# A change to a kernel

A Trainium2 kernel in Tile for eight cores. Each change is traced through the code before it is run; then its result is given, and at the end why.

## The inputs

From the reference program:

~~~python
D_MODEL = 1024
BATCH = 1
SEQ = 1024
DEPTH = 2
GRID_W = 64
N_EVEN = (DEPTH + 1) // 2
N_ODD = DEPTH // 2
EPS = 1e-6
DA_HEADS = 4
DA_HEAD_DIM = 64
DA_WIDTH = DA_HEADS * 2 * DA_HEAD_DIM
Q_BLOCK = 128
T5_BUCKETS = 32
T5_MAX_DIST = 128
LRU_WIDTH = D_MODEL // 2
LRU_BLOCKS = 8
LRU_BLOCK = LRU_WIDTH // LRU_BLOCKS
CONV_W = 4
CONV_PAD = (2, 1)
LRU_C = 8.0
EVEN_IN = 4 * DA_WIDTH + 2 * LRU_WIDTH
EVEN_MIX = DA_WIDTH + LRU_WIDTH
NA_HEADS = 16
NA_HEAD_DIM = 64
NA_WIDTH = NA_HEADS * NA_HEAD_DIM
NA_WIN_R = 8
NA_WIN_C = 16
ODD_IN = 4 * NA_WIDTH
kernel_name = "hybrid_diffattn_rglru_natten_encoder"
_drawn_inputs = setup_float32
def setup_float32(seed: int = 0) -> dict:
    key = jax.random.key(0)
    ks = jax.random.split(key, 24)
    f32 = jnp.float32
    D = D_MODEL
    nrm = lambda k, shape, s: jax.random.normal(k, shape, f32) * s
    a0 = jax.random.uniform(ks[16], (N_EVEN, 2, LRU_WIDTH), f32, 0.9, 0.999)
    p0 = a0 ** (1.0 / LRU_C)
    lru_lambda = jnp.log(p0) - jnp.log1p(-p0)
    return {
        "x": nrm(ks[0], (BATCH, SEQ, D), 1.0),
        "c": nrm(ks[1], (BATCH, D), 1.0),
        "ada_w": nrm(ks[2], (DEPTH, D, 3 * D), 0.5 * D ** -0.5),
        "ada_b": nrm(ks[3], (DEPTH, 3 * D), 0.01),
        "norm_g": 1.0 + nrm(ks[4], (DEPTH, D), 0.02),
        "final_g": 1.0 + nrm(ks[5], (D,), 0.02),
        "t5_table": nrm(ks[6], (DA_HEADS, T5_BUCKETS), 0.5),
        "even_w_in": nrm(ks[7], (N_EVEN, D, EVEN_IN), D ** -0.5),
        "even_w_out": nrm(ks[8], (N_EVEN, EVEN_MIX, D), EVEN_MIX ** -0.5),
        "da_lam": nrm(ks[9], (N_EVEN, 4, DA_HEAD_DIM), 0.1),
        "da_subln_g": 1.0 + nrm(ks[10], (N_EVEN, 2 * DA_HEAD_DIM), 0.02),
        "lru_conv_w": nrm(ks[11], (N_EVEN, CONV_W, LRU_WIDTH), CONV_W ** -0.5),
        "lru_conv_b": nrm(ks[12], (N_EVEN, LRU_WIDTH), 0.01),
        "lru_w_a": nrm(ks[13], (N_EVEN, 2, LRU_BLOCKS, LRU_BLOCK, LRU_BLOCK), LRU_BLOCK ** -0.5),
        "lru_b_a": nrm(ks[14], (N_EVEN, 2, LRU_WIDTH), 0.01),
        "lru_w_x": nrm(ks[15], (N_EVEN, 2, LRU_BLOCKS, LRU_BLOCK, LRU_BLOCK), LRU_BLOCK ** -0.5),
        "lru_b_x": nrm(ks[17], (N_EVEN, 2, LRU_WIDTH), 0.01),
        "lru_lambda": lru_lambda,
        "odd_w_in": nrm(ks[18], (N_ODD, D, ODD_IN), D ** -0.5),
        "odd_w_out": nrm(ks[19], (N_ODD, NA_WIDTH, D), NA_WIDTH ** -0.5),
        "na_rpb": nrm(ks[20], (N_ODD, NA_HEADS, 2 * NA_WIN_R - 1, 2 * NA_WIN_C - 1), 0.3),
    }
def setup_float32(seed=0):
    import zlib
    import numpy as np
    out = dict(_drawn_inputs(seed))
    spreads = {}
    factors = {'norm_g': 5.652,
     't5_table': 6.088,
     'da_lam': 8.0,
     'da_subln_g': 8.0,
     'lru_conv_b': 4.292,
     'lru_b_a': 8.0,
     'lru_b_x': 8.0,
     'na_rpb': 7.455}
    for name, (base, spread) in spreads.items():
        noise = np.random.default_rng([zlib.crc32(name.encode()), seed]).standard_normal(out[name].shape)
        drawn = base * np.exp(spread * noise) if base else spread * noise
        out[name] = __import__('jax').numpy.asarray(drawn.astype(out[name].dtype))
    for name, factor in factors.items():
        out[name] = (out[name] * factor).astype(out[name].dtype)
    return out
def setup_inputs():
    return {k: jnp.asarray(v).astype(jnp.bfloat16) for k, v in setup_float32(0).items()}
~~~

## The kernel

This version passes the check below. Parts that the changes do not touch are left out, as marked.

~~~python
import numpy as np
import ml_dtypes
import concourse.bass as bass
from concourse import mybir
from concourse.libnrt import PhysicalAddress
from concourse.replica_groups import get_dma_mask_from_physical, logical_to_physical_core_id
BF = mybir.dt.bfloat16
HF = mybir.dt.float16
F32 = mybir.dt.float32
A = mybir.AluOpType
AF = mybir.ActivationFunctionType
X = mybir.AxisListType.X
ALL = ("core_a", "core_b", "hbm")
GROUPS = [list(range(8))]
EPS = 1e-6
NEG = -1.0e30
def input_shard_spec():
    return {
        "x": (None, ALL, None),
        "ada_w": (None, None, ALL),
        "ada_b": (None, ALL),
        "lru_conv_w": (None, None, ALL),
# ... lines 23 to 29 left out
def _bucket(rel):
    nb, max_exact = 16, 8
    n = np.abs(rel)
    nf = np.maximum(n, 1).astype(np.float32)
    large = max_exact + (
        np.log(nf / np.float32(max_exact)) / np.float32(np.log(128 / max_exact)) * np.float32(nb - max_exact)
    ).astype(np.int32)
    large = np.minimum(large, nb - 1)
    return np.where(rel > 0, nb, 0) + np.where(n < max_exact, n, large)
# ... lines 39 to 60 left out
def kernel(tc, ins, outs):
    _body(tc, ins, outs, None)
def _body(tc, ins, outs, dbg):
    nc = tc.nc
    with (
        tc.sbuf_pool(name="sb", bufs=1) as sb,
        tc.sbuf_pool(name="wk", bufs=2) as wk,
        tc.psum_pool(name="ps", bufs=2) as ps,
        tc.tile_pool(name="dr", bufs=1, space=bass.MemoryType.DRAM) as dr,
    ):
        E = mybir.EngineType
        with tc.manual_schedule(engines={E.PE, E.Activation}):
            _emit(tc, nc, ins, outs, sb, wk, ps, dr, dbg or (lambda *a: None))
def _emit(tc, nc, ins, outs, sb, wk, ps, dr, dbg):
# ... lines 75 to 78 left out
    SYNC = mybir.DependencyInfo(mybir.DependencyClass.Sync, mybir.DependencyReason.DATA)
    def pp(shape, dt=F32, name="pp"):
        return ps.tile(shape, dt, name=name, tag="pp", bufs=2)
    def ps2(shape, dt=F32, name="S"):
        return ps.tile(shape, dt, name=name, tag="S", bufs=2)
    def ps1(shape, dt=F32, name="PT"):
        return ps.tile(shape, dt, name=name, tag="PT", bufs=2)
    def load(out, in_, gate=None, eng=None):
        d = (eng or nc.sync).dma_start(out=out, in_=in_)
        if gate is not None:
            tc.add_manual_dep(d.ins, gate.ins.name, SYNC)
        return d
    def warm(n):
        w = ps1([128, 512], name="warm")
        for _ in range(n):
            nc.tensor.matmul(w[:], lhsT=onesb[:], rhs=xrow[:, 0:512], start=True, stop=True)
    nc.scalar.preload_act_table_set("exp_and_others")
    xrow = sb.tile([128, 1024], BF, name="xrow")
    load(xrow[:], ins["x"][0])
    vra = sb.tile([30, 128], BF, name="vra")
    vrb = sb.tile([10, 128], BF, name="vrb")
    nc.vector.memset(vrb[:], 0.0)
    wab = sb.tile([128, 2, 128], BF, name="wab")
    nc.vector.memset(wab[:], 0.0)
    load(vra[0:8, :], ins["c"][0].rearrange("(r f) -> r f", f=128), eng=nc.scalar)
    pk = sb.tile([128, 256], HF, name="pk")
# ... lines 105 to 107 left out
    ada0 = sb.tile([128, 8, 384], BF, name="ada0", tag="ada0")
# ... lines 109 to 113 left out
    dalam = sb.tile([128, 4, 64], BF, name="dalam")
# ... lines 115 to 123 left out
    W0 = sb.tile([128, 8, 640], BF, name="W0", tag="W0")
    win0 = ins["even_w_in"][0].rearrange("(k p) (j c) -> p k j c", p=128, c=512)
    def load_w0(j, gate=None):
        load(W0[:, :, j * 128:(j + 1) * 128], win0[:, :, j, bass.ds(h_sp * 128, 128)], gate)
    t5c = sb.tile([32, 1], BF, name="t5c")
    onehot = sb.tile([32, 2048], BF, name="onehot", tag="oh")
# ... lines 130 to 134 left out
    mhalf = sb.tile([128, 8], F32, name="mhalf")
    nc.vector.memset(mhalf[:], -0.5)
    ones = sb.tile([128, 128], HF, name="ones")
    nc.vector.memset(ones[:], 1.0)
    onesb = sb.tile([128, 128], BF, name="onesb")
    nc.vector.memset(onesb[:], 1.0)
    cst = sb.tile([128, 3], F32, name="cst")
# ... lines 142 to 144 left out
    xpad = sb.tile([64, 1027], HF, name="xpad")
    nc.vector.memset(xpad[:, 0:2], 0.0)
    nc.vector.memset(xpad[:, 1026:1027], 0.0)
    RP = 768
    rz = sb.tile([2, RP], BF, name="rz")
    nc.vector.memset(rz[:], 0.0)
    def rstd_col(ssq, n, cols, name):
        ms = wk.tile([128, cols], F32, name=name + "_ms", tag="rs_ms")
        nc.vector.tensor_scalar(ms[:], ssq, 1.0 / n, EPS, A.mult, A.add)
        r = wk.tile([128, cols], F32, name=name, tag="rs_r")
        nc.gpsimd.tensor_tensor(r[:], ms[:], mhalf[:, 0:cols], A.pow)
        return r
    junk = sb.tile([128, 1024], BF, name="junk")
    identb = sb.tile([128, 128], BF, name="identb")
    nc.vector.tensor_copy(identb[:], ident)
    ssq0 = wk.tile([128, 2], F32, name="ssq0")
# ... lines 161 to 165 left out
    junk2 = sb.tile([128, 512], BF, name="junk2")
    nc.vector.tensor_tensor_reduce(junk2[:], xrow[:, 512:1024], xrow[:, 512:1024], 1.0, 0.0, A.mult, A.add,
                                   accum_out=ssq0[:, 1:2])
    sst = wk.tile([128, 1], F32, name="sst")
# ... lines 170 to 173 left out
    vc = sb.tile([128, 30], F32, name="vc")
    nc.vector.tensor_copy(vc[:], pv[:])
    th = wk.tile([128, 8], F32, name="th")
    nc.scalar.activation(th[:], vc[:, 0:8], AF.Tanh, scale=0.5)
    xh = sb.tile([128, 1024], HF, name="xh", tag="xh")
    for q in range(2):
        nc.vector.tensor_scalar(xh[:, q * 512:(q + 1) * 512], xrow[:, q * 512:(q + 1) * 512], r0[:], None, A.mult)
    cact = sb.tile([128, 8, 2], BF, name="cact")
    def c_act():
        nc.vector.scalar_tensor_tensor(th[:], th[:], 1.0, vc[:, 0:8], A.add, A.mult)
        nc.vector.tensor_scalar(th[:], th[:], 0.5, None, A.mult)
        nc.vector.tensor_copy(cact[:, :, 0], th[:])
        nc.vector.tensor_tensor(cact[:, :, 1], th[:], cact[:, :, 0], A.subtract)
    def mods_mm(l, ada):
        pm = (pp if l == 0 else ps1)([128, 3, 2], name="pm")
        for b in range(3):
            for k in range(8):
                nc.tensor.matmul(pm[:, b, :], lhsT=ada[:, k, b * 128:(b + 1) * 128], rhs=cact[:, k, :],
                                 start=(k == 0), stop=(k == 7))
        mod = sb.tile([128, 3], F32, name=f"mod{l}")
        nc.vector.tensor_tensor(mod[:], pm[:, :, 0], vc[:, 24 + 3 * l:27 + 3 * l], A.add)
        nc.vector.tensor_tensor(mod[:], pm[:, :, 1], mod[:], A.add)
        return mod
    def amul_of(l, modall):
        mf = modall[:].rearrange("p a b -> p (a b)")
        amul = sb.tile([128, 8], F32, name=f"amul{l}")
        nc.vector.scalar_tensor_tensor(amul[:], mf[:, 8:16], 1.0, vc[:, 8 + 8 * l:16 + 8 * l], A.add, A.mult)
        return mf, amul
    hs0 = sb.tile([128, 2, 8, 64], HF, name="hs0", tag="hs")
    hT = sb.tile([128, 2, 8, 512], HF, name="hT", tag="hbuf")
    modall0 = sb.tile([128, 8, 3], F32, name="modall0")
    with tc.collective(replica_groups=GROUPS, shared_outs=[hT[:], modall0[:]], sems=3) as cc:
        xps = []
        for q in range(2):
            xp = pp([128, 4, 128], HF, name="xhT")
            for k in range(4):
                kk = 4 * q + k
                nc.tensor.transpose(xp[:, k, :], xh[:, kk * 128:(kk + 1) * 128], ident)
            xps.append(xp)
        for c in range(2):
            for q in range(2):
                dst = hs0[:, c, 4 * q:4 * q + 4, :].rearrange("p k (r t) -> p k r t", r=2)
                src = xps[q][:].rearrange("p k (r c t) -> p c k r t", r=2, c=2)[:, c]
                if q == 0:
                    sent = nc.vector.tensor_copy(dst, src)
                else:
                    nc.scalar.copy(dst, src)
        c_act()
        def bc(c):
            return cc.remote_dma_broadcast_einops(hT[:, c], hs0[:, c].rearrange("p k t -> p (k t)"), remote_sem=cc.sems[c],
                                                  repeat="R p f -> S p R f")
        incs = [bc(0)]
        mod0 = mods_mm(0, ada0)
        inc2 = cc.remote_dma_broadcast_einops(modall0[:], mod0[:], remote_sem=cc.sems[2], repeat="R p f -> S p R f")
        incs.append(bc(1))
        cc.wait_inc(cc.sems[0], incs[0], acquire=[hT[:, 0]])
        cc.wait_inc(cc.sems[2], inc2, acquire=[modall0[:]])
        cc.wait_inc(cc.sems[1], incs[1], acquire=[hT[:, 1]])
    load_w0(0, sent)
    load_w0(3, sent)
    for d in range(2):
        sl = slice(d * 64, (d + 1) * 64)
        load(wab[sl, 0, sl], ins["lru_w_a"][0, d, 0])
        load(wab[sl, 1, sl], ins["lru_w_x"][0, d, 0])
    pvb = ps1([128, 10], BF, name="pvb")
    nc.tensor.transpose(pvb[:], vrb[:], identb[0:10, 0:10])
    vb = sb.tile([128, 10], F32, name="vb")
    nc.vector.tensor_copy(vb[:], pvb[:])
    ls = wk.tile([128, 2], F32, name="ls")
    for d in range(2):
        nc.vector.tensor_tensor_reduce(junk[:, 0:64], dalam[:, 2 * d, :], dalam[:, 2 * d + 1, :], 1.0, 0.0, A.mult, A.add,
                                       accum_out=ls[:, d:d + 1])
    hb = sb.tile([128, 2], F32, name="hb")
    nc.vector.tensor_scalar(hb[:], vb[:, 7:9], 0.5, None, A.mult)
    subl = sb.tile([128, 1], F32, name="subl")
    nc.vector.tensor_scalar(subl[:], vb[:, 0:1], 0.4, None, A.mult)
    dw = sb.tile([64, 4, 64], HF, name="dw")
# ... lines 251 to 253 left out
    le = wk.tile([128, 2], F32, name="le")
    nc.scalar.activation(le[:], ls[:], AF.Exp)
    spa = wk.tile([128, 1], F32, name="spa")
    nc.vector.tensor_scalar(spa[:], vb[:, 9:10], -1.0, None, A.mult)
    nc.vector.tensor_tensor(spa[:], spa[:], vb[:, 9:10], A.min)
    spt = wk.tile([128, 1], F32, name="spt")
    nc.scalar.activation(spt[:], spa[:], AF.Exp)
    spl = wk.tile([128, 1], F32, name="spl")
    nc.scalar.activation(spl[:], spt[:], AF.Ln, bias=cst[:, 0:1])
    nc.scalar.preload_act_table_set("exp_and_others")
    neglam = sb.tile([128, 1], F32, name="neglam")
    nc.vector.scalar_tensor_tensor(neglam[:], le[:, 1:2], -0.2, le[:, 0:1], A.add, A.subtract)
    spm = wk.tile([128, 1], F32, name="spm")
    nc.vector.tensor_scalar(spm[:], vb[:, 9:10], 0.0, None, A.min)
    sp4 = sb.tile([128, 2], F32, name="sp4")
# ... lines 269 to 272 left out
    for q in range(16):
        nc.tensor.matmul(pt5[:, q:q + 1], lhsT=onehot[:, q::16], rhs=t5c[:], start=True, stop=True)
    trow = sb.tile([128, 16], BF, name="trow")
    nc.vector.tensor_copy(trow[:], pt5[:])
    td = dr.tile([1, 2112], BF, name="td")
    load(td[0:1, bass.ds(m_sp * 64, 2048)].rearrange("o (p q) -> (o p) q", q=16), trow[:])
    xTp = ps2([128, 8, 128], BF, name="xTp")
    for k in range(8):
        nc.tensor.transpose(xTp[:, k, :], xrow[:, k * 128:(k + 1) * 128], identb[:])
    xT = sb.tile([128, 8, 128], BF, name="xT")
# ... lines 283 to 286 left out
    def affine(c):
        for k in range(8):
            t = hT[:, c, :, k * 64:(k + 1) * 64]
            aff.append(nc.vector.tensor_scalar(t, t, amul0[:, k:k + 1], mf0[:, k:k + 1], A.mult, A.add))
    def proj(c, wsl, tag=pp):
        p = tag([128, 512], name="pj")
        for k in range(8):
            nc.tensor.matmul(p[:].rearrange("p (r t) -> p r t", t=64), lhsT=W0[:, k, wsl],
                             rhs=hT[:, c, :, k * 64:(k + 1) * 64], start=(k == 0), stop=(k == 7))
        return p
    pid_pe = nc.tensor.partition_id()
    m_pe = pid_pe % 2
    hTm = hT[:].rearrange("p c r (k m t) -> p c r k m t", m=2, t=32)
    def proj_m(c, wsl, tag=pp):
        p = tag([128, 256], name="pj")
        for k in range(8):
            nc.tensor.matmul(p[:].rearrange("p (r t) -> p r t", t=32), lhsT=W0[:, k, wsl],
                             rhs=hTm[:, c, :, k, bass.ds(m_pe, 1), :], start=(k == 0), stop=(k == 7))
        return p
    kT = sb.tile([128, 16, 2, 32], HF, name="kT")
    vT = sb.tile([128, 16, 2, 32], HF, name="vT")
    qT = sb.tile([128, 4, 128], HF, name="qT")
    sga = sb.tile([128, 512], HF, name="sga")
    tga = sb.tile([128, 512], F32, name="tga", tag="tga")
    sgb = sb.tile([128, 16, 2, 32], HF, name="sgb")
    tgb = sb.tile([128, 16, 2, 32], F32, name="tgb", tag="ta")
    def proj_k(c):
        p = proj(c, slice(128, 256))
        nc.scalar.copy(kT[:, :, c, :], p[:].rearrange("p (r t) -> p r t", t=32))
    def proj_v(c):
        p = proj(c, slice(256, 384))
        nc.scalar.copy(vT[:, :, c, :], p[:].rearrange("p (r t) -> p r t", t=32))
    def proj_q(c):
        p = proj_m(c, slice(0, 128))
        nc.vector.tensor_scalar(qT[:, 2 * c:2 * c + 2, ::-1], p[:].rearrange("p (b i) -> p b i", i=128), 0.125, None, A.mult)
    def proj_ga(c):
        sl = slice(c * 256, (c + 1) * 256)
        p = proj_m(c, slice(384, 512))
        nc.scalar.activation(tga[:, sl], p[:], AF.Tanh, scale=0.5)
        nc.vector.scalar_tensor_tensor(sga[:, sl], tga[:, sl], 1.0, p[:], A.add, A.mult)
    def proj_xg(c):
        p = proj(c, slice(512, 640))
        pr = p[:].rearrange("p (r t) -> p r t", t=32)
        nc.vector.tensor_copy(xpad[:, 2:1026].rearrange("p (r c t) -> p r c t", c=2, t=32)[:, :, c, :], pr[0:64])
        nc.scalar.activation(tgb[64:128, :, c, :], pr[64:128], AF.Tanh, scale=0.5)
        nc.vector.scalar_tensor_tensor(sgb[64:128, :, c, :], tgb[64:128, :, c, :], 1.0, pr[64:128], A.add, A.mult)
    st = {}
    def att_S(b):
        tiles = []
        for mm in range(2):
            S = ps2([128, 1024])
            lo, hi = mm * 64, (mm + 1) * 64
            for n in range(2):
                nc.tensor.matmul(S[:, n * 512:(n + 1) * 512], lhsT=qT[lo:hi, b, :],
                                 rhs=kT[lo:hi].rearrange("p a b c -> p (a b c)")[:, n * 512:(n + 1) * 512],
                                 start=True, stop=True)
            tiles.append(S)
        st[b] = dict(S=tiles, nS=[], nmx=[], P=[], sm=[], D=[])
        for mm in range(2):
            nS = wk.tile([128, 1024], F32, name="nS", tag="nS")
            nmx = wk.tile([128, 1], F32, name="nmx", tag="nmx", bufs=6)
            x0 = 544 - 512 * (b % 2) - 32 * (b // 2)
            nc.vector.tensor_tensor_reduce(nS[:], tiles[mm][:], G[:, x0:x0 + 1024], -1.0, 3.0e38, A.add, A.min,
                                           accum_out=nmx[:])
            st[b]["nS"].append(nS)
            st[b]["nmx"].append(nmx)
    def att_exp(b, mm):
        P = wk.tile([128, 1024], HF, name="P", tag="P", bufs=4)
        sm = wk.tile([128, 1], F32, name="sm", tag="sm", bufs=6)
        nc.scalar.activation(P[:], st[b]["nS"][mm][:], AF.Exp, bias=st[b]["nmx"][mm][:], scale=-1.0, accum_out=sm[:])
        rr = wk.tile([128, 1], F32, name="rr", tag="rr", bufs=6)
        dv = nc.vector.reciprocal(rr[:], sm[:])
        D = wk.tile([128, 128], HF, name="D", tag="D", bufs=6)
        eng = nc.vector if b < 2 else nc.gpsimd
        if mm == 0:
            eng.tensor_scalar(D[:], flip, rr[:], None, A.mult)
        else:
            eng.tensor_scalar(D[:], flip, rr[:], neglam[:], A.mult, A.mult)
        st[b]["P"].append(P)
        st[b]["D"].append(D)
        return dv
    def att_PT(b):
        PT = wk.tile([128, 8, 128], HF, name="PTs", tag="PTs", bufs=3)
        for q in range(2):
            pt = ps1([128, 4, 128], name="pt")
            for j in range(4):
                kb = 4 * q + j
                for mm in range(2):
                    nc.tensor.matmul(pt[:, j, :], lhsT=st[b]["P"][mm][:, kb * 128:(kb + 1) * 128], rhs=st[b]["D"][mm][:],
                                     start=(mm == 0), stop=(mm == 1))
            if q == 0:
                nc.scalar.copy(PT[:, 0:4, :], pt[:])
            else:
                nc.vector.tensor_copy(PT[:, 4:8, :], pt[:])
        st[b]["PT"] = PT
    def att_AV(b):
        O = pp([128, 128], name="O")
        for kb in range(8):
            nc.tensor.matmul(O[:], lhsT=st[b]["PT"][:, kb, :], rhs=V[:, kb, :], start=(kb == 0), stop=(kb == 7))
        st[b]["O"] = O
    def att_norm(b):
        O = st[b]["O"]
        osq = wk.tile([128, 128], F32, name="osq")
        oss = wk.tile([128, 1], F32, name="oss")
        nc.vector.tensor_copy(osq[:], O[:])
        nc.vector.tensor_tensor_reduce(junk[:, 0:128], osq[:], osq[:], 1.0, 0.0, A.mult, A.add, accum_out=oss[:])
        rst = rstd_col(oss[:], 128, 1, "ro")
        On = wk.tile([128, 128], HF, name="On")
        nc.scalar.mul(On[:], osq[:], rst[:])
        st[b]["On"] = On
    def att_out(b):
        OT = pp([128, 128], HF, name="OT")
        nc.tensor.transpose(OT[:], st[b]["On"][:], ident)
        c, g = b // 2, b % 2
        nc.vector.scalar_tensor_tensor(asends[c][:, 4 * g:4 * g + 4, :].rearrange("p a b -> p (a b)"), OT[:], subl[:],
                                       sga[:, b * 128:(b + 1) * 128], A.mult, A.mult)
    asends = [sb.tile([128, 8, 32], HF, name=f"asend{c}") for c in range(2)]
    G = sb.tile([128, 1568], BF, name="G")
# ... lines 405 to 407 left out
    rpd = dr.tile([2, RP], BF, name="rpd")
# ... lines 409 to 416 left out
    ada1 = sb.tile([128, 8, 384], BF, name="ada1", tag="ada1")
    load(ada1[:], ins["ada_w"][1].rearrange("(k p) f -> p k f", p=128), gate)
    wo0b = sb.tile([128, 4, 1024], BF, name="wo0b")
    wb_src = ins["even_w_out"][0, 512:1024, :].rearrange("(r two p) f -> two p r f", p=64, two=2)
    load(wo0b[64:128], wb_src[0], gate)
    load(wo0b[0:64], wb_src[1], gate)
    wo0a = sb.tile([128, 4, 1024], BF, name="wo0a", tag="ada0")
    load(wo0a[:], ins["even_w_out"][0, 0:512, :].rearrange("(h p) f -> p h f", p=128), gate)
    G1 = sb.tile([128, 2, 500], BF, name="G1")
    mk = sb.tile([128, 1920], BF, name="mk", tag="oh")
    load(mk[:], mk_d[:, :], gate)
    fgb = sb.tile([128, 512], BF, name="fgb")
# ... lines 429 to 433 left out
    proj_xg(1)
    att_S(0)
    xc = sb.tile([128, 1024], HF, name="xc")
    for n in range(2):
        p = ps1([128, 512], name="pcv")
        for j in range(4):
# ... lines 440 to 444 left out
            nc.tensor.matmul(p[64:128, :], lhsT=dw[:, j, :], rhs=rev, start=(j == 0), stop=(j == 3))
        nc.scalar.activation(xc[:, n * 512:(n + 1) * 512], p[:], AF.Identity, bias=vb[:, 1:2])
    ta = sb.tile([128, 1024], F32, name="ta", tag="ta")
    tx = sb.tile([128, 1024], F32, name="tx", tag="tx")
    for n in range(2):
        sl = slice(n * 512, (n + 1) * 512)
        p = ps1([128, 512], name="pz")
        nc.tensor.matmul(p[:], lhsT=wab[:, 0, :], rhs=xc[:, sl], start=True, stop=True)
        nc.scalar.activation(ta[:, sl], p[:], AF.Tanh, bias=hb[:, 0:1], scale=0.5)
        p = ps1([128, 512], name="pz")
        nc.tensor.matmul(p[:], lhsT=wab[:, 1, :], rhs=xc[:, sl], start=True, stop=True)
        nc.scalar.activation(tx[:, sl], p[:], AF.Tanh, bias=hb[:, 1:2], scale=0.5)
        if n == 0:
            proj_ga(0)
    proj_q(1)
    att_S(1)
    att_exp(0, 0)
    att_exp(0, 1)
    aa = sb.tile([128, 1024], F32, name="aa", tag="aa")
    nc.scalar.activation(aa[:], ta[:], AF.Exp, bias=sp4[:, 0:1], scale=sp4[:, 0:1])
    a2 = sb.tile([128, 1024], F32, name="a2", tag="sq")
    nc.vector.scalar_tensor_tensor(a2[:], aa[:], 0.9999999, aa[:], A.min, A.mult)
    uu = sb.tile([128, 1024], F32, name="uu", tag="uu")
    nc.gpsimd.tensor_scalar(tx[:], tx[:], 1.0, None, A.add)
    nc.gpsimd.tensor_tensor(uu[:], tx[:], xc[:], A.mult)
    mu = sb.tile([128, 1024], F32, name="mu", tag="mu")
    proj_ga(1)
    nc.scalar.preload_act_table_set("natural_log_exp_and_others")
    att_PT(0)
    proj_v(0)
    att_exp(1, 0)
    att_exp(1, 1)
    att_S(2)
    nc.scalar.activation(mu[:], a2[:], AF.Ln, bias=cst[:, 0:1], scale=-1.0)
    nc.scalar.activation(mu[:], mu[:], AF.Exp, bias=cst[:, 1:2], scale=0.5)
    proj_v(1)
    mod1 = mods_mm(1, ada1)
    V = sb.tile([128, 8, 128], HF, name="V")
    vp = ps1([128, 8, 128], HF, name="vp")
    vTf = vT[:].rearrange("p a b c -> p (a b c)")
    for r in range(8):
        nc.tensor.transpose(vp[:, r, :], vTf[:, r * 128:(r + 1) * 128], ident)
    nc.vector.tensor_copy(V[:], vp[:])
    att_exp(2, 0)
    att_exp(2, 1)
    nc.vector.tensor_tensor(uu[:], uu[:], mu[:], A.mult)
    hh = sb.tile([128, 1024], HF, name="hh")
    nc.vector.tensor_tensor_scan(hh[:], aa[:], uu[:], 0.0, A.mult, A.add)
    att_AV(0)
    att_norm(0)
    att_PT(1)
    att_S(3)
    att_AV(1)
    att_norm(1)
    bsend = sb.tile([128, 1024], HF, name="bsend")
    mixb = sb.tile([128, 8, 128], HF, name="mixb")
    mixas = [sb.tile([128, 8, 32], HF, name=f"mixa{c}") for c in range(2)]
    modall1 = sb.tile([128, 8, 3], F32, name="modall1")
    mixc = sb.tile([128, 4, 128], HF, name="mixc")
    W1 = sb.tile([128, 8, 4, 128], BF, name="W1", tag="ada1")
    win1 = ins["odd_w_in"][0].rearrange("(k p) (j c) -> p k j c", p=128, c=1024)
    x1T = sb.tile([128, 2, 8, 64], F32, name="x1T", tag="sq")
    x1b = sb.tile([128, 2, 8, 64], HF, name="x1b", tag="xh")
    hs1 = sb.tile([128, 2, 8, 64], HF, name="hs1", tag="hs")
    h1 = sb.tile([128, 2, 8, 512], HF, name="h1", tag="hbuf")
    wo1 = []
    Bm = [[[None] * 3 for _ in range(2)] for _ in range(2)]
    def mask(hh_, rh, ty):
        c0, w = ((8, 24), (0, 32), (0, 24))[ty]
        mo = rh * 960 + (0, 288, 672)[ty]
        bt = sb.tile([128, 12, w], BF, name=f"bm{hh_}{rh}{ty}")
        y0 = 124 - 124 * rh + c0
        src = G1[:, hh_, y0:y0 + 372 - 31 + w]
        src = bass.AP(src.tensor, src.offset, [src.ap[0], [31, 12], [1, w]])
        nc.vector.tensor_tensor(bt[:], src, mk[:, mo:mo + 12 * w].rearrange("p (a b) -> p a b", b=w), A.add)
        Bm[hh_][rh][ty] = bt
    dg = sb.tile([128, 8, 128], HF, name="dg", tag="xh2")
    gb = sb.tile([128, 1024], BF, name="gb")
    def gate1():
        for n in range(2):
            p = ps1([128, 512], name="pg")
            nc.tensor.matmul(p[:], lhsT=ones[:], rhs=dg[:, 4 * n:4 * n + 4, :].rearrange("p a b -> p (a b)"),
                             start=True, stop=True)
            nc.scalar.copy(gb[:, n * 512:(n + 1) * 512], p[:])
    def lru_tail():
        for n in range(2):
            p = pp([128, 512], name="ph")
            nc.tensor.matmul(p[64:128, :], lhsT=ident[:, 0:64], rhs=hh[:, n * 512:(n + 1) * 512], start=True, stop=False)
            s0 = 1023 - n * 512
            src = hh[:, s0 - 511:s0 + 1]
            rev = bass.AP(src.tensor, src.offset + 511, [src.ap[0], [-1, 512]])
            nc.tensor.matmul(p[64:128, :], lhsT=ident[:, 64:128], rhs=rev, start=False, stop=True)
            nc.vector.tensor_tensor(bsend[64:128, n * 512:(n + 1) * 512], p[64:128, :],
                                           sgb[64:128].rearrange("p a b c -> p (a b c)")[:, n * 512:(n + 1) * 512], A.mult)
    with tc.collective(replica_groups=GROUPS, shared_outs=[mixb[64:128], mixas[0][:], mixas[1][:], modall1[:], h1[:]],
                       sems=6) as cc:
        att_PT(2)
        att_exp(3, 0)
        lru_tail()
        inc = cc.remote_dma_broadcast_einops(mixb[64:128], bsend[64:128].rearrange("p (s f) -> p s f", s=8),
                                             remote_sem=cc.sems[0], rearrange="R p S f -> S p R f")
        cc.wait_inc(cc.sems[0], inc, acquire=[mixb[64:128]])
        mb_src = mixb[64:128].rearrange("p (r two) f -> p two r f", two=2)
        load(mixc[0:64], mb_src[:, 1])
        nc.gpsimd.tensor_copy(mixc[64:128], mb_src[:, 0])
        mixcv = mixc[:].rearrange("p r (a c t) -> p r c a t", a=2, c=2)
        def send_a(c):
            i = cc.remote_dma_broadcast_einops(mixas[c][:], asends[c][:], remote_sem=cc.sems[1 + c], rearrange="R p S f -> S p R f")
            cc.wait_inc(cc.sems[1 + c], i, acquire=[mixas[c][:]])
        ys = {}
        def l0_mm(c, part):
            if part == 0:
                ys[c] = [pp([128, 4, 64], name="yT") for _ in range(2)]
                for blk in range(8):
                    for r in range(4):
                        nc.tensor.matmul(ys[c][blk // 4][:, blk % 4, :].rearrange("p (a t) -> p a t", a=2),
                                         lhsT=wo0b[:, r, blk * 128:(blk + 1) * 128], rhs=mixcv[:, r, c],
                                         start=(blk % 4 == 0 and r == 0), stop=False, skip_group_check=True)
                return
            for blk in range(8):
                y = ys[c][blk // 4][:, blk % 4, :]
                for h in range(4):
                    nc.tensor.matmul(y, lhsT=wo0a[:, h, blk * 128:(blk + 1) * 128],
                                     rhs=mixas[c][:, 2 * h:2 * h + 2, :].rearrange("p a b -> p (a b)"),
                                     start=False, stop=(h == 3), skip_group_check=True)
            for blk in range(8):
                y = ys[c][blk // 4][:, blk % 4, :]
                nc.vector.scalar_tensor_tensor(x1T[:, c, blk, :].rearrange("p (a t) -> p a t", a=2),
                                               y.rearrange("p (a t) -> p a t", a=2), mf0[:, 16 + blk:17 + blk],
                                               xT[:, blk, :].rearrange("p (a c t) -> p c a t", a=2, c=2)[:, c], A.mult, A.add)
        sqss = {}
        def l0_sq(c):
            sqss[c] = wk.tile([128, 8, 64], BF, name="sqs")
            for q in range(2):
                nc.scalar.activation(sqss[c][:, 4 * q:4 * q + 4], x1T[:, c, 4 * q:4 * q + 4], AF.Square)
        def l0_fin(c):
            pss = ps1([128, 64], name="pss")
            for blk in range(8):
                nc.tensor.matmul(pss[:], lhsT=onesb[:], rhs=sqss[c][:, blk, :], start=(blk == 0), stop=(blk == 7))
            rb = wk.tile([128, 64], F32, name="rb")
            nc.scalar.activation(rb[:], pss[:], AF.Ln, bias=cst[:, 2:3], scale=1.0 / 1024)
            nc.scalar.activation(rb[:], rb[:], AF.Exp, scale=-0.5)
            for k in range(8):
                last = nc.vector.scalar_tensor_tensor(hs1[:, c, k, :], x1T[:, c, k, :], amul1[:, k:k + 1], rb[:], A.mult, A.mult)
            i = cc.remote_dma_broadcast_einops(h1[:, c], hs1[:, c].rearrange("p k t -> p (k t)"), remote_sem=cc.sems[4 + c],
                                               repeat="R p f -> S p R f")
            cc.wait_inc(cc.sems[4 + c], i, acquire=[h1[:, c]])
            return last
        inc2 = cc.remote_dma_broadcast_einops(modall1[:], mod1[:], remote_sem=cc.sems[3], repeat="R p f -> S p R f")
        cc.wait_inc(cc.sems[3], inc2, acquire=[modall1[:]])
        att_out(0)
        att_out(1)
        send_a(0)
        dbg("asend0", asends[0][:])
        dlast = att_exp(3, 1)
        with tc.issue_after(dlast.ins):
            for ty in range(2):
                for rh in range(2):
                    mask(0, rh, ty)
                    mask(1, rh, ty)
        att_AV(2)
        att_norm(2)
        att_PT(3)
        mf1, amul1 = amul_of(1, modall1)
        for k in range(8):
            nc.gpsimd.tensor_scalar(dg[:, k, :], ident, mf1[:, 16 + k:17 + k], None, A.mult)
        for j in (1, 0, 2, 3):
            load(W1[:, :, j, :], win1[:, :, j, bass.ds(pid_sp * 128, 128)])
        wo1h = []
        for q, t in enumerate(("W0", "wo1b")):
            w = sb.tile([128, 4, 1024], BF, name=f"wo1{q}", tag=t)
            load(w[:], ins["odd_w_out"][0, q * 512:(q + 1) * 512, :].rearrange("(r p) f -> p r f", p=128), gate)
            wo1h.append(w)
        wo1 = [wo1h[r // 4][:, r % 4, :] for r in range(8)]
        l0_mm(0, 0)
        l0_mm(0, 1)
        att_AV(3)
        att_norm(3)
        att_out(2)
        l0_sq(0)
        att_out(3)
        send_a(1)
        l0_fin(0)
        gate1()
        l0_mm(1, 0)
        l0_mm(1, 1)
        l0_sq(1)
        fin = l0_fin(1)
        dbg("asend1", asends[1][:])
        dbg("bsend", bsend[64:128])
        dbg("x1T", x1T[:])
    nc.scalar.preload_act_table_set("exp_and_others")
    sh1 = sb.tile([128, 8, 2], HF, name="sh1")
# ... lines 638 to 644 left out
    bj = sb.tile([128, 6], F32, name="bj")
    nc.vector.tensor_copy(bj[:, 0:4], pb[:, :, 0])
    nc.vector.tensor_tensor(bj[:, 0:4], pb[:, :, 1], bj[:, 0:4], A.add)
    nc.vector.tensor_scalar(bj[:, 4:5], bj[:, 0:1], 0.125, None, A.mult)
    nc.vector.tensor_scalar(bj[:, 5:6], bj[:, 3:4], 0.5, None, A.mult)
    q1 = sb.tile([128, 4, 256], HF, name="q1")
    k1 = sb.tile([128, 16, 2, 32], HF, name="k1")
    v1 = sb.tile([128, 16, 2, 32], HF, name="v1")
    sg1 = sb.tile([128, 16, 2, 32], HF, name="sg1")
    tg1 = sb.tile([128, 16, 2, 32], HF, name="tg1", tag="tx")
    def proj1(c, j):
        p = pp([128, 512], name="pj1")
        for k in range(8):
            nc.tensor.matmul(p[:].rearrange("p (r t) -> p r t", t=64), lhsT=W1[:, k, j, :],
                             rhs=h1[:, c, :, k * 64:(k + 1) * 64], start=(k == 0), stop=(k == 7))
        pr = p[:].rearrange("p (r t) -> p r t", t=32)
        if j == 0:
            q1b = q1[:]
            q1r = bass.AP(q1b.tensor, q1b.offset + 512 * c + 255, [q1b.ap[0], [-16, 16], [256, 2], [-1, 16]])
            nc.scalar.activation(q1r, pr.rearrange("p r (b t) -> p r b t", t=16), AF.Identity, bias=bj[:, 4:5], scale=0.125)
        elif j == 1:
            nc.scalar.activation(k1[:, :, c, :], pr, AF.Identity, bias=bj[:, 1:2])
        elif j == 2:
            nc.vector.tensor_scalar(v1[:, :, c, :], pr, bj[:, 2:3], None, A.add)
        else:
            zg = wk.tile([128, 16, 32], HF, name="zg", bufs=1)
            nc.vector.tensor_scalar(zg[:], pr, bj[:, 3:4], None, A.add)
            nc.scalar.activation(tg1[:, :, c, :], zg[:], AF.Tanh, scale=0.5)
            nc.vector.scalar_tensor_tensor(sg1[:, :, c, :], tg1[:, :, c, :], 1.0, zg[:], A.add, A.mult)
    k1g = k1[:].rearrange("p r c t -> p r (c t)")
    v1g = v1[:].rearrange("p r c t -> p r (c t)")
    sg1g = sg1[:].rearrange("p r c t -> p r (c t)")
    dbg("q1", q1[:])
    wins = [(0, 24), (8, 32), (24, 32), (40, 24)]
    tiles = [(rh, cb) for cb in range(4) for rh in range(2)]
    nsends = [sb.tile([128, 16, 32], HF, name=f"nsend{c}") for c in range(2)]
    V1 = sb.tile([128, 16, 128], HF, name="V1", tag="aa")
    s1 = {}
    def na_S(i):
        rh, cb = tiles[i]
        w0, w = wins[cb]
        S = ps2([128, 2, 512], name="S1")
        for hd in range(2):
            lo, hi = hd * 64, (hd + 1) * 64
            nc.tensor.matmul(S[:, hd, 0:12 * w], lhsT=q1[lo:hi, cb, (1 - rh) * 128:(2 - rh) * 128],
                             rhs=k1g[lo:hi, 4 * rh:4 * rh + 12, w0:w0 + w], start=True, stop=True)
        s1[i] = dict(S=S, P=[], D=[])
    def na_soft(i):
        rh, cb = tiles[i]
        n = 12 * wins[cb][1]
        ty = (0, 1, 1, 2)[cb]
        S = s1[i]["S"]
        nS = wk.tile([128, 2, 384], F32, name="nS1", tag="nS")
        P = wk.tile([128, 2, 384], HF, name="P1", tag="P", bufs=4)
        for hd in range(2):
            nmx = wk.tile([128, 1], F32, name="nmx1", tag="nmx", bufs=6)
            nc.vector.tensor_tensor_reduce(nS[:, hd, 0:n], S[:, hd, 0:n], Bm[hd][rh][ty][:].rearrange("p a b -> p (a b)"),
                                           -1.0, 3.0e38, A.add, A.min, accum_out=nmx[:])
            sm = wk.tile([128, 1], F32, name="sm1", tag="sm", bufs=6)
            nc.scalar.activation(P[:, hd, 0:n], nS[:, hd, 0:n], AF.Exp, bias=nmx[:], scale=-1.0, accum_out=sm[:])
            rr = wk.tile([128, 1], F32, name="rr1", tag="rr", bufs=6)
            nc.vector.reciprocal(rr[:], sm[:])
            D = wk.tile([128, 128], HF, name="D1", tag="D", bufs=6)
            nc.gpsimd.tensor_scalar(D[:], flip, rr[:], 0.5, A.mult, A.mult)
            s1[i]["P"].append(P[:, hd])
            s1[i]["D"].append(D)
    def na_PT(i):
        rh, cb = tiles[i]
        ck = 4 * wins[cb][1]
        s1[i]["PT"] = []
        for hd in range(2):
            pt = ps1([128, 3, 128], name="pt1")
            for j in range(3):
                nc.tensor.matmul(pt[0:ck, j, :], lhsT=s1[i]["P"][hd][:, j * ck:(j + 1) * ck], rhs=s1[i]["D"][hd][:],
                                 start=True, stop=True)
            PT = wk.tile([128, 3, 128], HF, name="PT1", tag="PTs", bufs=3)
            if hd == 0:
                nc.scalar.copy(PT[0:ck], pt[0:ck])
            else:
                nc.vector.tensor_copy(PT[0:ck], pt[0:ck])
            s1[i]["PT"].append(PT)
    def na_AV(i):
        rh, cb = tiles[i]
        ck = 4 * wins[cb][1]
        O = pp([128, 128], name="O1")
        for hd in range(2):
            lo, hi = hd * 64, (hd + 1) * 64
            for j in range(3):
                nc.tensor.matmul(O[lo:hi, :], lhsT=V1[0:ck, cb * 4 + rh + j, lo:hi], rhs=s1[i]["PT"][hd][0:ck, j, :],
                                 start=(j == 0), stop=(j == 2))
        cc0 = 16 * (cb % 2)
        nc.vector.tensor_tensor(nsends[cb // 2][:, 8 * rh:8 * rh + 8, cc0:cc0 + 16], O[:].rearrange("p (r c) -> p r c", c=16),
                                sg1g[:, 8 * rh:8 * rh + 8, 16 * cb:16 * cb + 16], A.mult)
    def v_rows(cb):
        w0, w = wins[cb]
        vw = sb.tile([128, 16, w], HF, name=f"vw{cb}")
        nc.vector.tensor_copy(vw[:], v1g[:, :, w0:w0 + w])
        vps = pp([128, 4, 128], HF, name="vps")
        for rg in range(4):
            nc.tensor.transpose(vps[0:4 * w, rg, :], vw[:, 4 * rg:4 * rg + 4, :].rearrange("p a b -> p (a b)"), ident)
        nc.scalar.copy(V1[0:4 * w, cb * 4:cb * 4 + 4, :], vps[0:4 * w])
# ... lines 746 to 775 left out
    pair = sb.tile([128, 128], F32, name="pair")
    for n in range(2):
        nc.vector.tensor_tensor(pair[:, 64 * n:64 * n + 64], ident[:, 0:64], ident[:, 64:128], A.add)
    mixns = [sb.tile([128, 8, 64], HF, name=f"mixn{c}") for c in range(2)]
    every = sb.tile([128, 2, 8, 512], BF, name="every", tag="hbuf")
    obs = [sb.tile([128, 512], BF, name=f"ob{c}") for c in range(2)]
    ov = outs[0][0].rearrange("(r a c t) (n f) -> c n a t r f", r=8, a=2, c=2, n=2)
    with tc.collective(replica_groups=GROUPS, shared_outs=[mixns[0][:], mixns[1][:], every[:]], sems=4) as cc:
        def send_n(c):
            i = cc.remote_dma_broadcast_einops(mixns[c][:], nsends[c][:].rearrange("p (s a) c -> p s (a c)", s=8),
                                               remote_sem=cc.sems[c], rearrange="R p S f -> S p R f")
            cc.wait_inc(cc.sems[c], i, acquire=[mixns[c][:]])
        def out_res(c, p2):
            for n in range(2):
                for j in range(4):
                    nc.tensor.matmul(p2[64 * n:64 * n + 64, j * 128:(j + 1) * 128], lhsT=x1b[:, c, 4 * n + j, :], rhs=ident,
                                     start=(j == 0), stop=False, skip_group_check=True)
        def out_mm(c, p2, rs):
            for r in rs:
                for n in range(2):
                    nc.tensor.matmul(p2[64 * n:64 * n + 64, :], lhsT=mixns[c][:, r, :], rhs=wo1[r][:, n * 512:(n + 1) * 512],
                                     start=False, stop=(r == 7), skip_group_check=True)
        def out_norm(c, p2):
            fs = wk.tile([128, 1], F32, name="fs")
            nc.scalar.activation(junk[:, 0:512], p2[:], AF.Square, accum_out=fs[:])
            pf = ps1([128, 1], name="pf")
            nc.tensor.matmul(pf[:], lhsT=pair[:], rhs=fs[:], start=True, stop=True)
            rf = wk.tile([128, 1], F32, name="rf")
            nc.scalar.activation(rf[:], pf[:], AF.Ln, bias=cst[:, 2:3], scale=1.0 / 1024)
            nc.scalar.activation(rf[:], rf[:], AF.Exp, scale=-0.5)
            nc.vector.scalar_tensor_tensor(obs[c][:], p2[:], rf[:], fgb[:], A.mult, A.mult)
        def gather():
            for arm in tc.SwitchCoreId([mybir.EngineType.Pool]):
# ... lines 809 to 816 left out
                if r == 0:
                    for c in range(2):
                        cc.wait_inc(cc.sems[2 + c], sum(bin(m).count("1") for m in masks), acquire=[every[:, c]])
        def store(c):
            with tc.If(pid_sp == 0):
                for q in range(4):
                    n, a = q // 2, q % 2
                    nc.sync.dma_start(out=ov[c, n, a], in_=every[32 * q:32 * q + 32, c])
# ... lines 825 to 853 left out
        p2s.append(ps2([128, 512], name="p2"))
# ... lines 855 to 865 left out
~~~

## The check

Each version is built for the chip and then run in the instruction-level simulator with its race detector on. The run must end, and the outputs must be finite and agree with the reference within bounds. A version can fail by a data race, a semaphore race, a deadlock, NaN or inf, wrong values, a read of memory that it has not written, or a refusal by the build. The simulator fills memory that was never written with NaN and refuses most reads of bytes that still belong to an earlier tile. Tile gives a tile its slot at its first write; tiles of one tag take their slots in the order in which the code first writes them, while other ready work may be reordered; a deadlock over slots is found when the kernel is built.

## Change 1, to the kernel above

~~~diff
--- before.py
+++ after.py
@@ -319,9 +319,14 @@
     def proj_q(c):
         p = proj_m(c, slice(0, 128))
         nc.vector.tensor_scalar(qT[:, 2 * c:2 * c + 2, ::-1], p[:].rearrange("p (b i) -> p b i", i=128), 0.125, None, A.mult)
-    def proj_ga(c):
+    gap = {}
+    def proj_ga(c, tail=True):
+        gap[c] = proj_m(c, slice(384, 512))
+        if tail:
+            proj_ga_tail(c)
+    def proj_ga_tail(c):
         sl = slice(c * 256, (c + 1) * 256)
-        p = proj_m(c, slice(384, 512))
+        p = gap[c]
         nc.scalar.activation(tga[:, sl], p[:], AF.Tanh, scale=0.5)
         nc.vector.scalar_tensor_tensor(sga[:, sl], tga[:, sl], 1.0, p[:], A.add, A.mult)
     def proj_xg(c):
@@ -357,7 +362,7 @@
         rr = wk.tile([128, 1], F32, name="rr", tag="rr", bufs=6)
         dv = nc.vector.reciprocal(rr[:], sm[:])
         D = wk.tile([128, 128], HF, name="D", tag="D", bufs=6)
-        eng = nc.vector if b < 2 else nc.gpsimd
+        eng = nc.vector
         if mm == 0:
             eng.tensor_scalar(D[:], flip, rr[:], None, A.mult)
         else:
@@ -377,8 +382,9 @@
             if q == 0:
                 nc.scalar.copy(PT[:, 0:4, :], pt[:])
             else:
-                nc.vector.tensor_copy(PT[:, 4:8, :], pt[:])
+                ev = nc.vector.tensor_copy(PT[:, 4:8, :], pt[:])
         st[b]["PT"] = PT
+        return ev
     def att_AV(b):
         O = pp([128, 128], name="O")
         for kb in range(8):
@@ -388,11 +394,17 @@
         O = st[b]["O"]
         osq = wk.tile([128, 128], F32, name="osq")
         oss = wk.tile([128, 1], F32, name="oss")
-        nc.vector.tensor_copy(osq[:], O[:])
-        nc.vector.tensor_tensor_reduce(junk[:, 0:128], osq[:], osq[:], 1.0, 0.0, A.mult, A.add, accum_out=oss[:])
-        rst = rstd_col(oss[:], 128, 1, "ro")
         On = wk.tile([128, 128], HF, name="On")
-        nc.scalar.mul(On[:], osq[:], rst[:])
+        if b < 2:
+            nc.vector.tensor_copy(osq[:], O[:])
+            nc.vector.tensor_tensor_reduce(junk[:, 0:128], osq[:], osq[:], 1.0, 0.0, A.mult, A.add, accum_out=oss[:])
+            rst = rstd_col(oss[:], 128, 1, "ro")
+            nc.scalar.mul(On[:], osq[:], rst[:])
+        else:
+            nc.scalar.activation(osq[:], O[:], AF.Square, accum_out=oss[:])
+            nc.scalar.activation(oss[:], oss[:], AF.Ln, bias=cst[:, 2:3], scale=1.0 / 128)
+            nc.scalar.activation(oss[:], oss[:], AF.Exp, scale=-0.5)
+            nc.scalar.mul(On[:], O[:], oss[:])
         st[b]["On"] = On
     def att_out(b):
         OT = pp([128, 128], HF, name="OT")
@@ -468,33 +480,35 @@
     nc.gpsimd.tensor_scalar(tx[:], tx[:], 1.0, None, A.add)
     nc.gpsimd.tensor_tensor(uu[:], tx[:], xc[:], A.mult)
     mu = sb.tile([128, 1024], F32, name="mu", tag="mu")
-    proj_ga(1)
+    proj_ga(1, False)
+    att_exp(1, 0)
+    proj_ga_tail(1)
+    proj_v(0)
+    att_S(2)
+    att_exp(1, 1)
     nc.scalar.preload_act_table_set("natural_log_exp_and_others")
+    proj_v(1)
     att_PT(0)
-    proj_v(0)
-    att_exp(1, 0)
-    att_exp(1, 1)
-    att_S(2)
     nc.scalar.activation(mu[:], a2[:], AF.Ln, bias=cst[:, 0:1], scale=-1.0)
     nc.scalar.activation(mu[:], mu[:], AF.Exp, bias=cst[:, 1:2], scale=0.5)
-    proj_v(1)
-    mod1 = mods_mm(1, ada1)
     V = sb.tile([128, 8, 128], HF, name="V")
     vp = ps1([128, 8, 128], HF, name="vp")
     vTf = vT[:].rearrange("p a b c -> p (a b c)")
     for r in range(8):
         nc.tensor.transpose(vp[:, r, :], vTf[:, r * 128:(r + 1) * 128], ident)
     nc.vector.tensor_copy(V[:], vp[:])
+    mod1 = mods_mm(1, ada1)
     att_exp(2, 0)
+    att_PT(1)
     att_exp(2, 1)
+    att_AV(0)
+    att_S(3)
     nc.vector.tensor_tensor(uu[:], uu[:], mu[:], A.mult)
     hh = sb.tile([128, 1024], HF, name="hh")
     nc.vector.tensor_tensor_scan(hh[:], aa[:], uu[:], 0.0, A.mult, A.add)
-    att_AV(0)
     att_norm(0)
-    att_PT(1)
-    att_S(3)
     att_AV(1)
+    att_exp(3, 0)
     att_norm(1)
     bsend = sb.tile([128, 1024], HF, name="bsend")
     mixb = sb.tile([128, 8, 128], HF, name="mixb")
@@ -538,35 +552,26 @@
                                            sgb[64:128].rearrange("p a b c -> p (a b c)")[:, n * 512:(n + 1) * 512], A.mult)
     with tc.collective(replica_groups=GROUPS, shared_outs=[mixb[64:128], mixas[0][:], mixas[1][:], modall1[:], h1[:]],
                        sems=6) as cc:
-        att_PT(2)
-        att_exp(3, 0)
-        lru_tail()
-        inc = cc.remote_dma_broadcast_einops(mixb[64:128], bsend[64:128].rearrange("p (s f) -> p s f", s=8),
-                                             remote_sem=cc.sems[0], rearrange="R p S f -> S p R f")
-        cc.wait_inc(cc.sems[0], inc, acquire=[mixb[64:128]])
-        mb_src = mixb[64:128].rearrange("p (r two) f -> p two r f", two=2)
-        load(mixc[0:64], mb_src[:, 1])
-        nc.gpsimd.tensor_copy(mixc[64:128], mb_src[:, 0])
-        mixcv = mixc[:].rearrange("p r (a c t) -> p r c a t", a=2, c=2)
         def send_a(c):
             i = cc.remote_dma_broadcast_einops(mixas[c][:], asends[c][:], remote_sem=cc.sems[1 + c], rearrange="R p S f -> S p R f")
             cc.wait_inc(cc.sems[1 + c], i, acquire=[mixas[c][:]])
         ys = {}
-        def l0_mm(c, part):
-            if part == 0:
+        def l0_mm(c, part, first):
+            if part == first:
                 ys[c] = [pp([128, 4, 64], name="yT") for _ in range(2)]
-                for blk in range(8):
-                    for r in range(4):
-                        nc.tensor.matmul(ys[c][blk // 4][:, blk % 4, :].rearrange("p (a t) -> p a t", a=2),
-                                         lhsT=wo0b[:, r, blk * 128:(blk + 1) * 128], rhs=mixcv[:, r, c],
-                                         start=(blk % 4 == 0 and r == 0), stop=False, skip_group_check=True)
-                return
             for blk in range(8):
                 y = ys[c][blk // 4][:, blk % 4, :]
-                for h in range(4):
-                    nc.tensor.matmul(y, lhsT=wo0a[:, h, blk * 128:(blk + 1) * 128],
-                                     rhs=mixas[c][:, 2 * h:2 * h + 2, :].rearrange("p a b -> p (a b)"),
-                                     start=False, stop=(h == 3), skip_group_check=True)
+                for r in range(4):
+                    one = dict(start=(part == first and blk % 4 == 0 and r == 0), stop=(part != first and r == 3),
+                               skip_group_check=True)
+                    if part == 0:
+                        nc.tensor.matmul(y.rearrange("p (a t) -> p a t", a=2), lhsT=wo0b[:, r, blk * 128:(blk + 1) * 128],
+                                         rhs=mixcv[:, r, c], **one)
+                    else:
+                        nc.tensor.matmul(y, lhsT=wo0a[:, r, blk * 128:(blk + 1) * 128],
+                                         rhs=mixas[c][:, 2 * r:2 * r + 2, :].rearrange("p a b -> p (a b)"), **one)
+            if part == first:
+                return
             for blk in range(8):
                 y = ys[c][blk // 4][:, blk % 4, :]
                 nc.vector.scalar_tensor_tensor(x1T[:, c, blk, :].rearrange("p (a t) -> p a t", a=2),
@@ -592,19 +597,27 @@
             return last
         inc2 = cc.remote_dma_broadcast_einops(modall1[:], mod1[:], remote_sem=cc.sems[3], repeat="R p f -> S p R f")
         cc.wait_inc(cc.sems[3], inc2, acquire=[modall1[:]])
+        att_PT(2)
         att_out(0)
         att_out(1)
         send_a(0)
-        dbg("asend0", asends[0][:])
-        dlast = att_exp(3, 1)
+        att_exp(3, 1)
+        att_AV(2)
+        att_norm(2)
+        lru_tail()
+        inc = cc.remote_dma_broadcast_einops(mixb[64:128], bsend[64:128].rearrange("p (s f) -> p s f", s=8),
+                                             remote_sem=cc.sems[0], rearrange="R p S f -> S p R f")
+        cc.wait_inc(cc.sems[0], inc, acquire=[mixb[64:128]])
+        mb_src = mixb[64:128].rearrange("p (r two) f -> p two r f", two=2)
+        load(mixc[0:64], mb_src[:, 1])
+        nc.gpsimd.tensor_copy(mixc[64:128], mb_src[:, 0])
+        mixcv = mixc[:].rearrange("p r (a c t) -> p r c a t", a=2, c=2)
+        dlast = att_PT(3)
         with tc.issue_after(dlast.ins):
             for ty in range(2):
                 for rh in range(2):
                     mask(0, rh, ty)
                     mask(1, rh, ty)
-        att_AV(2)
-        att_norm(2)
-        att_PT(3)
         mf1, amul1 = amul_of(1, modall1)
         for k in range(8):
             nc.gpsimd.tensor_scalar(dg[:, k, :], ident, mf1[:, 16 + k:17 + k], None, A.mult)
@@ -616,18 +629,18 @@
             load(w[:], ins["odd_w_out"][0, q * 512:(q + 1) * 512, :].rearrange("(r p) f -> p r f", p=128), gate)
             wo1h.append(w)
         wo1 = [wo1h[r // 4][:, r % 4, :] for r in range(8)]
-        l0_mm(0, 0)
-        l0_mm(0, 1)
+        att_out(2)
         att_AV(3)
         att_norm(3)
-        att_out(2)
-        l0_sq(0)
+        l0_mm(0, 1, 1)
         att_out(3)
         send_a(1)
+        l0_mm(0, 0, 1)
+        l0_sq(0)
         l0_fin(0)
         gate1()
-        l0_mm(1, 0)
-        l0_mm(1, 1)
+        l0_mm(1, 0, 0)
+        l0_mm(1, 1, 0)
         l0_sq(1)
         fin = l0_fin(1)
         dbg("asend1", asends[1][:])
~~~

### Trace

1. The diff, hunk by hunk.
 - `proj_ga` splits into a matmul part and `proj_ga_tail`. The PSUM tile (tag "pp") is kept in `gap[c]`.
 - `att_exp`: D is always built on Vector.
 - `att_PT` returns the Vector copy `ev`.
 - `att_norm` for b >= 2: Square, Ln, Exp and mul on Scalar. It reads O (tag "pp") directly and touches `oss`, `On` and `cst[:, 2:3]`.
 - Mid-section: `proj_ga_tail(1)`, `proj_v`, `att_S(2)`, `att_PT(0)`, `mods_mm(1)`, `att_PT(1)`, `att_AV(0)`, `att_S(3)` and `att_exp(3, 0)` move. Tags S, nS, P, PT and pp are involved.
 - Collective: the mixb send moves behind `send_a(0)`. `l0_mm` gains `first`.
 - Masks now queue behind `att_PT(3)`'s copy.
 - Tail: `att_out(2)`, `att_AV(3)`, `att_norm(3)`, `l0_mm(0, 1, 1)`, `att_out(3)`, `send_a(1)`, `l0_mm(0, 0, 1)`, `l0_sq(0)`.

2. Split gate projection. `proj_ga(1, False)` first writes one pp tile of [128, 256] F32. Next on Scalar come `att_exp(1, 0)` and then the Tanh that reads `gap[1]`. On PE, `proj_v(0)` takes the other pp slot and `proj_v(1)` then needs one of these two slots back. Does the tail depend on anything behind `proj_v(1)`? It does not: `att_exp(1, 0)` needs nS(1,0), which needs S(1) and the slot of nS(0,0), released by `att_exp(0, 0)`. All of these are earlier, so the slot comes free.

3. S and nS slots. Tag S has 2 slots and nS has 2. `att_S(2)` is now written before `att_exp(1, 1)`. Its two PSUM tiles wait for the reduces that read S(1,0) and S(1,1). Those reduces write nS into slots freed by `att_exp(0, 0)` and `att_exp(0, 1)`, both earlier on Scalar. nS(2,0) needs `att_exp(1, 0)` and nS(2,1) needs `att_exp(1, 1)`. Neither exponential waits on a later PE instruction. `att_S(3)` needs nS(2,1) written, hence `att_exp(1, 1)`, which is earlier. There is no cycle.

4. P (4), D (6) and PTs (3). P(2,0) takes the slot of P(0,0), whose last reader is `att_PT(0)`, placed earlier on PE. P(3,0) takes that of P(1,0), read by `att_PT(1)`, which stands before `att_S(3)`. P(3,1) takes P(1,1) from the same call. D(3,0) reuses D(0,0), released by `att_PT(0)`. PTs(3) reuses PTs(0), last read in `att_AV(0)`. Each release is ahead in the written order.

5. The PT tag in PSUM. `vp`, `pm` and the two `pt` tiles of `att_PT(1)` follow each other. `vp` is read by a Vector copy and `pm` by Vector adds that need `vc`, long written. `att_PT(1)` frees its first tile by a Scalar copy and its second by Vector. V is written from `vp` before `att_AV(0)`, and both halves of `vT` are copied by `proj_v(0)` and `proj_v(1)` before the transposes.

6. New `att_norm` for b = 2 and 3. Scalar may read PSUM, and Square with `accum_out` gives the sum of squares. Then Ln of `oss/128 + cst[:, 2:3]` and Exp of -0.5 times that give the reciprocal root. The fill of `cst` is left out, but the same column is the Ln bias for the 1/1024 mean in `l0_fin`. `On` is O times that per-partition scale, and O stays in its pp slot until the mul. Ln and Exp share the set loaded by the preload. `oss` is read and written in place on one engine through tracked tiles. Nothing is wrong here.

7. `l0_mm` arithmetic. For part == first, `start` is true at blk 0 and blk 4 with r = 0, one per tile. The Trainium skill's PSUM page says that such a matmul clears the bits of the whole bank, so blk 1 to 3 overwrite on first touch and then add. `stop` is set only for the second part. With first = 1, wo0a comes first and wo0b later, giving the same sum. `mixcv` is bound before `l0_mm(0, 0, 1)` runs. The numbers hold.

8. The semaphores keep their indices: modall1 on 3, asend0 on 1, mixb on 0, asend1 on 2. Each has one broadcast and one wait, and all cores run the same order. The mixb send no longer precedes `send_a(0)`, and `send_a(0)` needs only `att_out(0)` and `att_out(1)`, which do not read mixb. That closes.

9. pp slots in the first part of the collective. `pp` is `ps.tile(..., tag="pp", bufs=2)`. O0 and O1 hold both slots and are freed by the Vector copies in `att_norm`. OT0 and OT1 take them and are freed by `att_out`'s Vector product. O2 is freed by the Scalar mul. The two `ph` tiles are freed by Vector products, and OT2 likewise. O3 is freed by `nc.scalar.mul(On[:], O[:], oss[:])`. At most two are live at any point.

10. pp slots in the tail: how many are live when `att_out(3)` runs? `l0_mm(0, 1, 1)` executes `ys[c] = [pp([128, 4, 64], name="yT") for _ in range(2)]`. At blk 0, r = 0 the first yT gets a slot (when OT2 is gone), and at blk 4 the second yT gets the other (when O3 is gone). After 32 matmuls, `if part == first: return` leaves before the `scalar_tensor_tensor` reads. Both slots are now held by yT(0,0) and yT(0,1).

11. The next PE instruction is in `att_out(3)`: `OT = pp([128, 128], HF, name="OT")`, then `nc.tensor.transpose(OT[:], ...)`. That is a third tile of a two-slot tag, and its slot is due at this transpose. Which accesses would free a yT? They are the part 0 matmuls in `l0_mm(0, 0, 1)` and the reads into `x1T` behind them, all written later.

12. Can PE run `l0_mm(0, 0, 1)` before the transpose? `with tc.manual_schedule(engines={E.PE, E.Activation})` keeps PE in written order, and `l0_mm(0, 0, 1)` stands after `att_out(3)` and `send_a(1)`. So the transpose waits for a yT release, the release waits for PE matmuls, and these wait behind the transpose. The old code ran both parts of `l0_mm(0, ...)`, reads included, before `att_out(2)` and `att_out(3)`, so no third tile arose there.

13. Is there another tag or spare bank for OT? PSUM has 8 banks: S takes 2 x 2, pp 2 and PT 2, so it is full. `att_out` still calls `pp`. The cycle stands and does not depend on timing.

14. Remaining places. `l0_mm(1, 0, 0)` followed directly by `l0_mm(1, 1, 0)` has no pp allocation between its parts. The masks behind `dlast` only read G1 and mk. `l0_fin(0)` and `gate1` use the PT tag.

15. Weighing: the one fault found is the slot cycle over tag "pp", between yT(0,0), yT(0,1) and OT of block 3. It holds on every schedule and would be met when the kernel is built, ahead of any data comparison. The forecast is a deadlock.

Verdict before the run: it deadlocks (chance of passing: 3 in 100).

### Result

The version deadlocked.

~~~text
concourse.bass_interp.DeadlockException: Deadlock detected!
Tile OT_939 (needed by I-940, InstMatmult from kernel.py::411) is waiting for a slot of tag 'pp' of pool 'ps' (bufs=2); all of that tag's slots are held by yT_905, yT_906.
If the tiles on a line above must be live at the same time, raise bufs= for their tag or give some of them another tag.
Core 0, ins I-941, InstTensorScalarPtr from kernel.py::413 deadlocked waiting for instruction I-940, InstMatmult from kernel.py::411 to complete in instruction I-941
Core 0, ins I-942, InstRemoteDMABroadcastHostgenTriggerAnt from kernel.py::556 deadlocked waiting for instruction I-941, InstTensorScalarPtr from kernel.py::413 to complete in instruction I-942
Core 0, ins I-943, InstRemoteWaitInc from kernel.py::557 deadlocked waiting for instruction I-942, InstRemoteDMABroadcastHostgenTriggerAnt from kernel.py::556 to complete in instruction I-943
Core 0, ins I-944, InstMatmult from kernel.py::568 deadlocked waiting for instruction I-940, InstMatmult from kernel.py::411 to start in instruction I-944
Core 0, ins I-945, InstMatmult from kernel.py::568 deadlocked waiting for instruction I-944, InstMatmult from kernel.py::568 to start in instruction I-945
Core 0, ins I-946, InstMatmult from kernel.py::568 deadlocked waiting for instruction I-945, InstMatmult from kernel.py::568 to start in instruction I-946
Core 0, ins I-949, InstMatmult from kernel.py::568 deadlocked waitin
~~~

## Trying a fix

Steps 10 to 12 found it: yT_905 and yT_906 are `l0_mm(0, 1, 1)`'s pair, OT_939 is `att_out(3)`'s third "pp" tile, and I-944 is the first part 0 matmul behind transpose I-940. Taking OT from "PT" keeps the new order.

~~~diff
--- before.py
+++ after.py
@@ -408,5 +408,5 @@
         st[b]["On"] = On
     def att_out(b):
-        OT = pp([128, 128], HF, name="OT")
+        OT = ps1([128, 128], HF, name="OT")
         nc.tensor.transpose(OT[:], st[b]["On"][:], ident)
         c, g = b // 2, b % 2
~~~

The two yT tiles may now stay open across `att_out(3)`. OT needs 256 bytes per partition in an existing one-bank PT slot, so PSUM does not grow. OT0 and OT1 follow the `pt` tiles of `att_PT(2)`, OT2 and OT3 those of `att_PT(3)`; earlier copies free them, and Vector products free every OT. The remaining risk is a race or a numerical fault that the deadlock hid, for example in the new norm, whose `cst` fill is left out. Chance of passing: 86 in 100.

The patched version passed the check.

The pass confirms that moving OT to "PT" cures the fault for the check, and that no second fault was hidden behind it there; the patched version was not run on a chip. The change's order stays whole. What it gives up is some slack in "PT": `att_PT(3)` now waits for the products that read OT0 and OT1, and `pss` in `l0_fin(0)` for OT2's. Writing `att_out(3)` before `l0_mm(0, 1, 1)` is another place to mend, untested.

## Why change 1 failed

The rule comes from the stated check and the code: a slot is freed only after its tile's last access, and `manual_schedule` holds PE to the written order. An accumulation left open by `if part == first: return` therefore keeps its slots until its second part. Before the change, both parts and the reads into `x1T` ran together, ahead of `att_out(2)` and `att_out(3)`, so no other "pp" tile was asked for in between.

On a chip. The build stops while the instructions are being ordered, so no program exists and nothing reaches a chip.

The trace in hindsight. The forecast of the trace was right, and by the real cause. Steps 10 to 12 decided it. Step 13's count, 4 + 2 + 2 = 8 banks, holds, but a full PSUM did not leave OT without a place: the "PT" slots are free again by `att_out(3)`, which the patched version uses.

Step 14 is false in "The masks behind `dlast` only read G1 and mk": each mask also writes a fresh tile `bt`. The outcome does not change.

Step 6 rested partly on the unseen fill of `cst`, inferred from its use in `l0_fin`. The deadlock itself says nothing on the numbers and semaphores of steps 6 to 8. The patched version keeps the new `att_norm`, the moved sends and the accumulation order, so its pass settles those doubts for the check.

To carry over. When an accumulation is split so that its PSUM tiles stay open across other calls, count the live tiles of that tag at each call in between. If PE order is fixed, check that no call there needs a slot freed only by the accumulation's second part.
